# A change to a kernel

A Trainium2 kernel in raw Bass. Each change is traced through the code before it is run; then its result is given, and at the end why.

## The inputs

From the reference program:

~~~python
D_MODEL = 1024
BATCH = 1
SEQ = 1024
DEPTH = 1
MIX_WIDTH = D_MODEL
HG_HEADS = 4
HG_DK = 128
HG_DV = 128
HG_KEY_WIDTH = HG_HEADS * HG_DK
HG_VAL_WIDTH = HG_HEADS * HG_DV
HG_CHUNK = 64
ATT_HEADS = 8
ATT_KV_HEADS = 2
ATT_GROUP = ATT_HEADS // ATT_KV_HEADS
ATT_HD = 64
ATT_Q_WIDTH = ATT_HEADS * ATT_HD
ATT_KV_WIDTH = ATT_KV_HEADS * ATT_HD
WINDOW = 128
ATT_BLOCK = 128
HG_COLS = 2 * HG_KEY_WIDTH + 2 * HG_VAL_WIDTH
ATT_COLS = ATT_Q_WIDTH + 2 * ATT_KV_WIDTH
IN_COLS = HG_COLS + ATT_COLS
D_FF = 2816
CONV_W = 3
EPS = 1e-6
POOL_WINDOWS = (2, 4, 8, 16)
N_POOL_GROUPS = len(POOL_WINDOWS)
POOL_GROUP_DIM = D_MODEL // 8
POOL_W = N_POOL_GROUPS * POOL_GROUP_DIM
FOX_HEADS = 8
FOX_HEAD_DIM = 64
FOX_W = FOX_HEADS * FOX_HEAD_DIM
Q_BLOCK = 128
OFF_POOL = 0
OFF_Q = OFF_POOL + POOL_W
OFF_K = OFF_Q + FOX_W
OFF_V = OFF_K + FOX_W
OFF_F = OFF_V + FOX_W
OFF_GP = OFF_F + FOX_HEADS
OFF_GF = OFF_GP + D_MODEL
IN_W = OFF_GF + D_MODEL
N_MEM = 256
X_HEADS = 4
def setup_inputs(seed=0):
    out = dict(first_inputs(seed))
    for name, value in second_inputs(seed + 1).items():
        if name != "x":
            out[name + "_2"] = value
    return out
def setup_inputs(seed=0):
    import zlib
    import numpy as np
    out = dict(_drawn_inputs(seed))
    spreads = {}
    factors = {'b_attn': 3.208,
     'hg_norm_w': 4.715,
     'sinks': 8.0,
     'norm_ffn_w': 3.562,
     'conv_b': 4.933,
     'conv_b_2': 8.0}
    for name, (base, spread) in spreads.items():
        noise = np.random.default_rng([zlib.crc32(name.encode()), seed]).standard_normal(out[name].shape)
        drawn = base * np.exp(spread * noise) if base else spread * noise
        out[name] = __import__('jax').numpy.asarray(drawn.astype(out[name].dtype))
    for name, factor in factors.items():
        out[name] = (out[name] * factor).astype(out[name].dtype)
    return out
~~~

## The kernel

This version passes the check below. Parts that the changes do not touch are left out, as marked.

~~~python
from contextlib import ExitStack
import concourse.bass as bass
from concourse import mybir
F32 = mybir.dt.float32
F32R = mybir.dt.float32r
BF16 = mybir.dt.bfloat16
I32 = mybir.dt.int32
U8 = mybir.dt.uint8
ALU = mybir.AluOpType
ACT = mybir.ActivationFunctionType
AX = mybir.AxisListType
P = 128
T = 1024
D = 1024
KT = D // P
HALF = 512
CH = 256
DFF = 2816
FG = DFF // CH
NBLK = T // P
MEM = 256
EPS = 1e-6
NEG = -1e30
HG = 4
LEVELS = 7
HG_SCALE = 128 ** -0.5
PARAM_ROWS = [
# ... lines 28 to 34 left out
PCOL = {}
# ... lines 36 to 40 left out
N_CONSTS = 28
N_MASK_STEPS = 3
N_PARAM_DMAS = sum(len(r) for r in PARAM_ROWS)
def weight_segments(a):
    def tiles(w):
        return w.rearrange("o (k p) n -> p (o k) n", p=P)
# ... lines 47 to 84 left out
        for slot, _ in chunks:
            used[slot] += iters
    return out
def program(nc, a, out):
# ... lines 89 to 102 left out
    with ExitStack() as ctx:
# ... lines 104 to 114 left out
        UH, UHf = two_names("UH", [P, KT, T])
        UL, ULf = two_names("UL", [P, KT, T])
        raw = [sb(f"raw{s}", [P, 2048]) for s in range(2)]
        WH, WHf = two_names("WH", [P, 7680])
# ... lines 119 to 124 left out
        aL, aLf = two_names("aL", [P, 2, T])
        prm = sb("prm", [P, 4, P])
        both_ident = sb("both_ident", [P, 2 * P])
        ident, turned_ident = both_ident[:, 0:P], both_ident[:, P:2 * P]
        ones = sb("ones", [P, P])
# ... lines 130 to 132 left out
        small = sb("small", [P, 104])
        natural = sb("natural", [P, 32])
        eps, eps_squared = small[:, 0:1], small[:, 1:2]
        nsink = small[:, 8:16]
        lb = small[:, 16:20]
        omlb = small[:, 20:24]
        psink = small[:, 76:84]
        binv = small[:, 72:73]
        invt = small[:, 84:100]
        sm = small[:, 24:64]
        XTf = XT[:].rearrange("p k t -> p (k t)")
        PS = ctx.enter_context(nc.psum_tensor("PS", [P, 8, HALF], F32))
        def pair(n):
            return PS[:, 2 * n:2 * n + 2, :].rearrange("p b n -> p (b n)")
        def sc(at, n):
            return SC[:, at:at + n]
        def half(h):
            return slice(h * HALF, (h + 1) * HALF)
        def pc(name, j=0):
            t, at, _ = PCOL[name]
            return prm[:, t, at + j:at + j + 1]
        xres = dram("xres", (D, T))
        zq1 = dram("zq1", (HG * P, T))
        zf1 = dram("zf1", (HG * P, T))
# ... lines 157 to 166 left out
        mk = dram("mk", (512, MEM))
        mv = dram("mv", (MEM, 512))
# ... lines 169 to 173 left out
        consts_ready, masks_ready = sem("consts_ready"), sem("masks_ready")
# ... lines 175 to 191 left out
        class Stage:
# ... lines 193 to 197 left out
            def count(self, what, total):
                return counter(f"{type(self).__name__.lower()}_{what}", total)
# ... lines 200 to 205 left out
            def after(self, e, back=1):
                if self.index > back and not self.follows:
                    e.wait_ge(pe_stage, self.index - back)
                    e.wait_ge(act_stage, self.index - back)
                    e.wait_ge(dve_stage, self.index - back)
# ... lines 211 to 221 left out
            return (wh[slot][:].rearrange("p (k n) -> p k n", n=n), wl[slot][:].rearrange("p (k n) -> p k n", n=n))
        XN = XTf.rearrange("p (b n) -> p b n", b=NBLK)
# ... lines 224 to 239 stand in the diff
                self.e, self.b = c("half_sums0", 1), c("half_sums1", 7)
            def load(self, sp, q):
                sp.dma_start(XN[:, 2 * q:2 * q + 2, :], a["x"].rearrange("o (b p) n -> p (o b) n", p=P)[:, 2 * q:2 * q + 2, :])\
# ... lines 243 to 245 left out
            def turned(self, h, k):
                if h == 0:
                    return sc(k * HALF, HALF)
                return (aHf, aLf)[k // 4][:, k % 4 // 2, half(k % 2)]
            def keep(self, act, h):
                act.wait_ge(*self.raw_done(KT * (h + 1)))
                xs = xres.rearrange("(k p) t -> p k t", p=P)[:, :, half(h)]
                if h == 0:
                    act.dma_start(xs, sc(0, 4 * T).rearrange("p (k n) -> p k n", k=KT)).then_inc(self.stored[0].sem, 16)
# ... lines 255 to 264 stand in the diff
                for t, names in enumerate(PARAM_ROWS):
                    for name, n in names:
                        _, at, _ = PCOL[name]
                        if name == "conv_w_2a":
                            src = a["conv_w_2"].rearrange("o c (m p) -> (o c m) p", p=P)[0:88]
                        elif name == "conv_w_2b":
                            src = a["conv_w_2"].rearrange("o c (m p) -> (o c m) p", p=P)[88:132]
                        elif name == "conv_w":
                            src = a[name].rearrange("o c (m p) -> (o c m) p", p=P)
                        elif len(a[name].shape) == 1:
# ... lines 275 to 287 stand in the diff
                    act.activation(natural[:, 10 + j:10 + j + n], natural[:, j:j + n], ACT.Ln, bias=eps, scale=1.0 / D).then_inc(self.ln.sem, 1)
# ... lines 289 to 399 stand in the diff
                bound(dve.tensor_tensor(sm[:, 20:24], sm[:, 12:16], sm[:, 16:20], ALU.add), 4)
# ... lines 401 to 406 stand in the diff
                self.on_tensor, self.totals = on_tensor, [counter(name, (KT - 1) * (len(on_tensor) > 0)) for name in ("pooling_full", "pooling_hi")]
                self.phases, self.banks, self.y, self.residual, self.store = phases, banks, y, residual, store
                kinds = [kind for kind, _ in phases]
                n, split = len(phases), kinds[-1] in ("split", "turned")
# ... lines 411 to 413 left out
                self.sq, self.acc, self.sums = s("sq", KT * own), [counter(f"half_acc{h}", (KT - 1) * (own - ((h, 1) in on_tensor))) for h in range(2)], s("sums", n)
# ... lines 415 to 425 left out
            def between(self, pe, h, pos, k):
                if (h, pos, k) == (0, 0, KT - 1):
                    pe.wait_ge(*self.added(2 * KT))
                if (h, pos, k) == (0, 1, 0):
                    self.add_up_both(pe, 1)
            def buf(self, slot, h):
                return sc(slot * T + h * HALF, HALF)
            def beside(self, pe, h, slot, k):
                if (h, slot, k) == (0, 0, 5 if self.on_tensor else 2):
                    self.add_up(pe, 1, 0)
                if self.on_tensor and (h, slot) == (0, 1) and 1 <= k < 5:
                    self.total(pe, 1, (2 * k - 2, 2 * k - 1))
# ... lines 438 to 484 left out
            def squares(self, act, h, p, ks):
                for k in ks:
                    act.wait_ge(*self.xn[h](k + 1))
                    self.square(act, h, p, k, XT[:, k, half(h)])
# ... lines 489 to 513 left out
            def rstd(self, act, h, p):
                self.logarithm(act, h, p)
                self.root(act, h, p)
# ... lines 517 to 543 left out
            def keep(self, act, h):
                act.wait_ge(*self.xn[h](KT))
                act.dma_start(xres.rearrange("(k p) t -> p k t", p=P)[:, :, half(h)], XT[:, :, half(h)]).then_inc(self.stored[h].sem, 16)
# ... lines 547 to 551 left out
            def high(self, act, h, ks):
                for k in ks:
                    act.wait_ge(*self.u_ready[h](self.u0 + k + 1))
                    act.activation(UH[:, k, half(h)], self.weighted_input(h, k), ACT.Copy).then_inc(self.hi[h].sem, 1)
# ... lines 556 to 564 left out
            def low(self, dve, h, k):
                dve.wait_ge(*self.hi[h](k + 1))
                dve.tensor_tensor(UL[:, k, half(h)], self.weighted_input(h, k), UH[:, k, half(h)].bitcast(F32),
                                  ALU.subtract).then_inc(self.lo[h].sem, 1)
# ... lines 569 to 644 left out
        class FFN(Stage):
# ... lines 646 to 666 left out
            def count(self, what, total):
                return counter(self.SHARED.get(what, "ffn_" + what), total)
# ... lines 669 to 1259 left out
            def gpsimd(self, pool):
                def units(c):
                    order = self.unit_order(c)
                    def high(j):
# ... lines 1264 to 1269 left out
                    def low(j):
# ... lines 1271 to 1284 left out
                def rows(n):
# ... lines 1286 to 1293 left out
                    for j in range(5):
                        if j < 4:
                            cols = slice(j * HALF, (j + 1) * HALF)
                            pool.tensor_copy(wh[slot][:, cols], raw[n % 2][:, cols]).then_inc(self.rows_hi.sem, 1)
                        if j:
                            cols = slice((j - 1) * HALF, j * HALF)
                            pool.wait_ge(*self.rows_hi(4 * n + j))
                            ins = pool.tensor_tensor(wl[slot][:, cols], raw[n % 2][:, cols], wh[slot][:, cols].bitcast(F32), ALU.subtract)
                    ins.then_inc(self.rows_ready.sem, 1)
# ... lines 1303 to 1306 left out
            def held(self):
                return {self.SLOTS[n % 3]: self.chunk_done(n) for n in range(self.CHUNKS - 3, self.CHUNKS)}
        class First(Stage):
            follows = True
# ... lines 1311 to 1316 stand in the diff
            def __init__(self, name, enter):
                self.enter = enter
                super().__init__(name)
            @staticmethod
            def parts(what):
                return 1 if what in ("mk", "mv") else 4
            @staticmethod
            def beside(h):
                return range(8) if h < HG - 1 else (0, 1, 2, 3, 5)
            def setup(self):
# ... lines 1327 to 1335 stand in the diff
                for what, _, seg, pos in self.CHUNKS:
                    at += self.parts(what)
                    release(seg, pos, self.q_full, at, 0)
                self.m_full, self.m_hi, self.m_lo = c("half_acc1", KT), c("half_hi0", KT), c("half_lo0", KT)
# ... lines 1340 to 1370 left out
                self.es = c("join_res1", 16)
                self.wQ = [self.b, self.k, self.q, self.v]
# ... lines 1373 to 1379 stand in the diff
                return self.M[l % 2][:, 0:HALF]
            def upper(self, l):
                return self.M[l % 2][:, HALF:T]
            def first_tiles(self, pe):
                for h in range(2):
                    for pos in range(2):
                        if h == 0:
                            pe.wait_ge(w_ready[pos], use("in1_fq", pos, 0) + 2)
                        H, L = weights(pos, KT)
# ... lines 1389 to 1397 stand in the diff
                    slot = segments[seg][1][pos][0]
# ... lines 1399 to 1405 stand in the diff
                            tokens = (2 * part, 2 * part + 1)
                        elif what == "mv":
# ... lines 1408 to 1428 left out
                        mm.then_inc(self.q_full.sem, 1)
# ... lines 1430 to 1439 stand in the diff
                        tr = pe.transpose(self.memory_tile(k)[:, b * P:(b + 1) * P], MN[:, b, k * P:(k + 1) * P], ident[:])
                    tr.then_inc(self.m_full.sem, 1)
            def memory_tile(self, k):
                return PS[:, 2 + k % 6, 0:MEM]
            def sums(self, pe, h):
                pe.wait_ge(*self.sq(h + 1))
# ... lines 1446 to 1452 left out
                def c(t, n):
                    return t[:, n * P:(n + 1) * P]
# ... lines 1455 to 1501 left out
            SPREAD = 3
# ... lines 1503 to 1506 left out
            def turn_values(self, pe):
                pe.wait_ge(*self.vz_done)
# ... lines 1509 to 1511 left out
                mm.then_inc(self.wV_turned.sem, 1)
            def window(self, pe, products):
                def scores(u):
# ... lines 1515 to 1519 left out
                        pe.wait_ge(*self.pr(HG * 8))
# ... lines 1521 to 1527 stand in the diff
                        r, t = i // 2, i % 2
                        rows = slice(r * 64, (r + 1) * 64)
                        mm = pe.matmul(self.scores_at(u)[:, i * CH:i * CH + nk * P], self.wQ[2 * g + t][rows, b * P:(b + 1) * P],
                                       self.wK[g][rows, k0 * P:(k0 + nk) * P], start=True, stop=True)
                    mm.then_inc(self.s_full.sem, 1)
                def turn(u):
# ... lines 1534 to 1536 left out
                    for j in range(nk):
                        for i in range(4):
                            tr = pe.transpose(PS[:, 2 + j, i * P:(i + 1) * P], self.wP[u % 3][:, i * CH + j * P:i * CH + (j + 1) * P], ident[:])
                    tr.then_inc(self.pt_full.sem, 1)
# ... lines 1541 to 1580 left out
            def scalar(self, act):
                uses, stored = [0] * 4, {}
                battn = PCOL["b_attn"][1]
                def store(j, dst, z, name):
# ... lines 1585 to 1630 stand in the diff
                                    store(j, {"f": zf1, "g": zg1, "q": zq1, "a": aq1}[what][rows, :], z, what + str(f))
                                elif what == "v":
                                    store(j, vt[:, 2 * part - 2:2 * part + 2, i * CH:(i + 1) * CH], z.rearrange("p (t n) -> p t n", t=4), f"v{i}{part // 2}")
                                elif what == "mk":
                                    store(j, mk[i * CH:(i + 1) * CH, :].rearrange("(f p) n -> p f n", p=P), o.rearrange("p (f n) -> p f n", f=2), "mk")
                                elif what == "mv":
# ... lines 1637 to 1643 stand in the diff
                        act.wait_ge(*stored[name])
                    act.dma_start(dst, src).then_inc(loaded.sem, 16)
                def load_rows(dst, src, h, loaded, what):
# ... lines 1647 to 1655 left out
                for n in range(self.AHEAD):
                    if n == 1:
                        for k in range(KT):
                            act.wait_ge(*self.m_full(k + 1))
                            if k == 0:
                                act.wait_ge(*self.enter.stored[1](32))
# ... lines 1662 to 1674 left out
                def squares(h):
                    act.wait_ge(*self.oo(h + 1))
                    if h:
                        act.wait_ge(*self.o_stored(16 * h))
                    act.activation(self.o, pair(3), ACT.Square).then_inc(self.sq.sem, 1)
# ... lines 1680 to 1766 left out
                def turned(u):
# ... lines 1768 to 1774 left out
                def high(u):
                    g, b = u // 8, u % 8
                    act.wait_ge(*self.wo_full(u + 1))
                    act.activation(UH[:, 4 + 2 * g:6 + 2 * g, b * P:(b + 1) * P], PS[:, 6 + u % 2, 0:CH].rearrange("p (t n) -> p t n", t=2),
                                   ACT.Copy).then_inc(self.wo_hi.sem, 1)
                for t in range(16 + 4):
# ... lines 1781 to 1786 left out
                    if t in self.HEADS_AT:
                        h = self.HEADS_AT.index(t)
                        act.wait_ge(*self.o_loaded(16))
                        act.activation(UH[:, h, :], ULf[:, h, :], ACT.Copy).then_inc(self.o_hi.sem, 1)
                    if t == 1:
                        root(last)
                    if t == 4:
                        act.wait_ge(*self.n2(HG))
                        act.activation(UH[:, last, :], self.o, ACT.Copy).then_inc(self.hi.sem, 1)
# ... lines 1796 to 1803 left out
                        act.dma_start(ULf[:, 0:last, :], o1.rearrange("(k p) t -> p k t", p=P)).then_inc(self.o_loaded.sem, 16)
# ... lines 1805 to 1810 stand in the diff
                                             op0=ALU.mult, op1=ALU.subtract).then_inc(self.m_lo.sem, 1)
# ... lines 1812 to 1826 left out
                def head_step(h, p):
# ... lines 1828 to 1836 left out
                    def decayed(l):
                        m = 64 >> l
                        _, e1 = halves(self.E[l % 2], m)
                        _, q1 = halves(self.q, m)
                        k, e0 = (t.rearrange("p (i a g h m) -> p i a g h m", a=2, h=2, m=m, i=NBLK // 2) for t in (self.k, self.E[l % 2]))
                        low = self.lower(l).rearrange("p (i g h m) -> p i g h m", h=2, m=m, i=NBLK // 2)
# ... lines 1843 to 1904 left out
                    if p == 7:
                        dve.wait_ge(*self.kv(h + 1))
                        for n in range(NBLK - 1):
                            s0, s1 = slice(n * P, (n + 1) * P), slice((n + 1) * P, (n + 2) * P)
                            if n == 0:
                                dve.tensor_copy(self.S[:, s1], pair(3)[:, s0]).then_inc(self.st.sem, 1)
                            else:
                                dve.wait_ge(*self.st(h * 7 + n))
                                dve.scalar_tensor_tensor(out=self.S[:, s1], in0=self.S[:, s0], scalar=self.ends[:, n:n + 1],
                                                         in1=pair(3)[:, s0], op0=ALU.mult, op1=ALU.add).then_inc(self.st.sem, 1)
# ... lines 1915 to 1920 stand in the diff
                    nk = self.window_keys(u % 8)[1]
# ... lines 1922 to 1951 left out
                def low(u):
                    g, b = u // 8, u % 8
                    dve.wait_ge(*self.wo_hi(u + 1))
                    t = UL[:, 4 + 2 * g:6 + 2 * g, b * P:(b + 1) * P]
                    dve.tensor_tensor(t, PS[:, 6 + u % 2, 0:CH].rearrange("p (t n) -> p t n", t=2),
                                      UH[:, 4 + 2 * g:6 + 2 * g, b * P:(b + 1) * P].bitcast(F32), ALU.subtract).then_inc(self.wo_lo.sem, 1)
                last = HG - 1
                for t in range(16 + 4):
                    if t < 16:
# ... lines 1961 to 1966 stand in the diff
                        gated(last)
                    if t == 5:
                        dve.wait_ge(*self.hi(1))
                        dve.tensor_tensor(UL[:, last, :], self.o, UH[:, last, :].bitcast(F32), ALU.subtract).then_inc(self.lo.sem, 1)
                    if 0 <= t - 4 < 16:
                        low(t - 4)
                    if t - 1 in self.HEADS_AT:
                        h = self.HEADS_AT.index(t - 1)
                        dve.wait_ge(*self.o_hi(h + 1))
                        dve.tensor_tensor(UL[:, h, :], ULf[:, h, :], UH[:, h, :].bitcast(F32), ALU.subtract).then_inc(self.o_lo.sem, 1)
        class Second(Stage):
# ... lines 1978 to 1980 left out
            AHEAD = 3
# ... lines 1982 to 2298 left out
            def high(self, act, gs):
                for g in gs:
                    act.activation(UH[:, g, :], XTf[:, g * T:(g + 1) * T], ACT.Copy).then_inc(self.hi.sem, 1)
# ... lines 2302 to 2321 left out
                def done(ins):
                    n[0] += 1
                    ins.then_inc(self.pool_steps.sem, 1)
                    dve.wait_ge(*self.pool_steps(n[0]))
# ... lines 2326 to 2434 left out
                def high(k):
                    if k % 2 == 0:
                        act.wait_ge(*second.turned_loaded[1 + k // 2](16))
                    act.activation(UH[:, 4 + k, :], (aHf, aLf)[k // 2][:, k % 2, :], ACT.Copy).then_inc(second.hi.sem, 1)
# ... lines 2439 to 2452 left out
                def low(k):
                    dve.wait_ge(*second.hi(4 + k + 1))
                    dve.tensor_tensor(UL[:, 4 + k, :], (aHf, aLf)[k // 2][:, k % 2, :], UH[:, 4 + k, :].bitcast(F32), ALU.subtract).then_inc(second.lo.sem, 1)
# ... lines 2456 to 2694 left out
                def turned(g):
                    act.wait_ge(*self.pt_full(2 * g + 2))
                    if g >= 1:
                        act.wait_ge(*self.o_full(g))
                    act.activation(self.PT[g // 4][0], PS[:, 4, :], ACT.Copy).then_inc(self.pt0.sem, 1)
                def high(g):
                    act.wait_ge(*self.o_full(g + 1))
                    act.activation(UH[:, g % 4, half(g // 4)], PS[:, 7, :], ACT.Copy).then_inc(self.o_hi.sem, 1)
# ... lines 2703 to 2791 left out
                def turned(g):
                    dve.wait_ge(*self.pt_full(2 * g + 2))
                    if g >= 1:
                        dve.wait_ge(*self.o_full(g))
                    dve.tensor_copy(self.PT[g // 4][1], PS[:, 5, :]).then_inc(self.pt1.sem, 1)
                def low(g):
                    dve.wait_ge(*self.o_hi(g + 1))
                    dve.tensor_tensor(UL[:, g % 4, half(g // 4)], PS[:, 7, :], UH[:, g % 4, half(g // 4)].bitcast(F32),
                                      ALU.subtract).then_inc(self.o_lo.sem, 1)
# ... lines 2801 to 2902 left out
            def rstd(self, act, b):
                act.wait_ge(*self.sq(2 * b + 2))
                act.wait_ge(*self.ln(b + 4 if b < 4 else 2 * b + 1))
                act.activation(natural[:, 24 + b:25 + b], natural[:, 2 * b + 1:2 * b + 2], ACT.Ln, bias=natural[:, 16 + b:17 + b], scale=1.0 / D).then_inc(self.ln.sem, 1)
                act.wait_ge(*self.ln(b + 5 if b < 4 else 2 * b + 2))
                act.activation(natural[:, 16 + b:17 + b], natural[:, 24 + b:25 + b], ACT.Exp, scale=-0.5).then_inc(self.rstd_ready.sem, 1)
# ... lines 2909 to 2931 left out
        enter = Enter("enter")
        first = First("first", enter)
# ... lines 2934 to 3084 left out
~~~

## The check

Each version is built for the chip and then run in the instruction-level simulator with its race detector on. The run must end, and the outputs must be finite and agree with the reference within bounds. A version can fail by a data race, a semaphore race, a deadlock, NaN or inf, wrong values, a read of memory that it has not written, or a refusal by the build. The simulator fills memory that was never written with NaN and refuses most reads of bytes that still belong to an earlier tile. The race detector takes semaphore waits and drains, with what follows from them, as order. Queue order serves between TensorE's matmuls and transposes, except in the row-tile case below; on another engine it does not order a compute instruction's write after an earlier compute instruction's read, whatever the distance. It also counts as data races, when nothing orders them, two engines on one PSUM bank and 32-partition quadrant, reads included; two matmuls from different row tiles of one tiling mode into one bank and quadrant; and two Pool instructions in which different Q7 cores both read or both write the same 16 partitions, the cores being counted from each operand's start partition. A wait on an engine's compute instruction covers its earlier compute instructions. Most reads of SBUF or PSUM bytes last written under another tensor's name are refused, padding included.

## Change 1, to the kernel above

~~~diff
--- before.py
+++ after.py
@@ -224,16 +224,20 @@
         MN = sc(4 * T, 2 * T).rearrange("p (b n) -> p b n", b=2)
         PR = ULf[:, 7, half(1)]
         MJ = XN[:, 0, :]
+        RS = WHf[:, 3 * 2048:3 * 2048 + T]
         UM = tuple(t[:].rearrange("p a (b n) -> p (a b) n", n=MEM) for t in (aH, aL))
         mem_loaded = counter("attend_loaded1", 16)
         class Enter(Stage):
             def setup(self):
                 c = counter
-                self.prm_loaded, self.p_full, self.v = self.count("prm_loaded", 16 * (N_PARAM_DMAS + 2)), self.count("p_full", 1), self.count("v", 0)
+                self.prm_loaded, self.p_full, self.p_done = self.count("prm_loaded", 16 * (N_PARAM_DMAS + 1)), self.count("p_full", 1), c("half_ln1", 1)
+                self.mix_loaded, self.mix_full, self.mix_done = c("hgrn_v_loaded", 16), c("join_full", 1), c("half_u0", 1)
+                self.diagonal, self.rows_full, self.rows_done = c("half_sq1", NBLK), c("half_acc1", 1), c("half_rstd1", 2)
+                self.mix = sm[:, 32:40]
                 self.x_loaded = [c(f"project_z_stored{q}", 16) for q in range(4)]
-                self.sq, self.ln, self.rs = c("half_sq0", 10), c("half_ln0", 3), c("half_rstd0", 3)
-                self.raw_full, self.raw_done = c("join_full", 2 * KT), c("join_free", 2 * KT)
-                self.by_act, self.by_dve = c("half_u0", 4), c("half_u1", 6)
+                self.sq, self.ln, self.rs = c("half_sq0", 10), c("half_ln0", 2), c("half_rstd0", 2)
+                self.raw_done = c("join_free", 2 * KT)
+                self.by_dve = c("half_u1", 2)
                 self.x_full = c("half_acc0", 2 * KT)
                 self.hi, self.lo = [c(f"half_hi{h}", KT) for h in range(2)], [c(f"half_lo{h}", KT) for h in range(2)]
                 self.stored = [c(f"half_stored{h}", 16 + 16 * h) for h in range(2)]
@@ -255,10 +259,8 @@
                     return
                 for j, t in enumerate((aHf, aLf)):
                     act.dma_start(xs[:, 4 * j:4 * j + 4, :], t[:].rearrange("p a (b n) -> p (a b) n", b=2)).then_inc(self.stored[1].sem, 16)
-            def raw_bank(self, h, k):
-                return k % 4 if h == 0 else 1 + 2 * (k % 2)
             def bank(self, h, k):
-                return 4 + k % 4 if h == 0 else (5, 7, 1, 3, 5, 7, 5, 7)[k]
+                return ((1, 3, 5, 7, 1, 3, 5, 7), (5, 7, 1, 3, 5, 7, 5, 7))[h][k]
             def scalar(self, act):
                 prow = PR.rearrange("p (t n) -> p t n", t=4)
                 act.wait_ge(consts_ready, 1)
@@ -275,13 +277,13 @@
                             src = a[name].rearrange("(m p) -> m p", p=P)
                         else:
                             src = a[name].rearrange("o (m p) -> (o m) p", p=P)[0:n]
-                        act.dma_start(prow[at:at + n, t, :], src).then_inc(self.prm_loaded.sem, 16)
+                        act.dma_start(prow[at:at + n, t, :], src).then_inc((self.mix_loaded if name == "norm_mix_w" else self.prm_loaded).sem, 16)
                 act.dma_start(small[0:1, 64:72], a["sinks"]).then_inc(self.prm_loaded.sem, 16)
                 act.dma_start(small[0:8, 72:73], a["b_forget_2"].rearrange("o n -> n o")).then_inc(self.prm_loaded.sem, 16)
                 def square(x, j):
-                    if j >= 3:
-                        act.wait_ge(*self.sq(j - 2))
-                    unused = UHf[:, 2 * (j % 3):2 * (j % 3) + 2, half(1)]
+                    if j >= 2:
+                        act.wait_ge(*self.sq(j - 1))
+                    unused = UHf[:, 4 + 2 * (j % 2):6 + 2 * (j % 2), half(1)]
                     act.activation(unused, x.rearrange("p (a n) -> p a n", a=2), ACT.Square, accum_out=natural[:, j:j + 1]).then_inc(self.sq.sem, 1)
                 def rstd(g, j, n):
                     act.wait_ge(*self.sq(j + n))
@@ -289,111 +291,112 @@
                     act.wait_ge(*self.ln(g + 1))
                     act.activation(natural[:, 20 + j:20 + j + n], natural[:, 10 + j:10 + j + n], ACT.Exp, scale=-0.5).then_inc(self.rs.sem, 1)
                     act.wait_ge(*self.rs(g + 1))
-                act.wait_ge(consts_ready, N_CONSTS)
-                for h in range(2):
-                    for b in range(4 * h, 4 * h + 4):
+                def squares(bs):
+                    for b in bs:
                         if b % 2 == 0:
                             act.wait_ge(*self.x_loaded[b // 2](16))
                         square(XN[:, b, :], b)
-                    rstd(h, 4 * h, 4)
-                    act.wait_ge(*self.raw_full(KT * (h + 1)))
-                    for b in (4 * h + 2, 4 * h + 3):
-                        act.activation(XN[:, b, :], XN[:, b, :], ACT.Copy, scale=natural[:, 20 + b:21 + b]).then_inc(self.by_act.sem, 1)
-                    self.keep(act, h)
-                    for k in range(KT):
+                def high(h, ks):
+                    for k in ks:
                         act.wait_ge(*self.x_full(KT * h + k + 1))
-                        act.activation(UH[:, k, half(h)], PS[:, self.bank(h, k), :], ACT.Copy, scale=pc("norm_mix_w", k))\
+                        act.activation(UH[:, k, half(h)], PS[:, self.bank(h, k), :], ACT.Copy, scale=self.mix[:, k:k + 1])\
                            .then_inc(self.hi[h].sem, 1)
+                act.wait_ge(consts_ready, N_CONSTS)
+                act.wait_ge(*self.mix_done(1))
+                high(0, range(KT))
+                squares((0, 1))
+                self.keep(act, 0)
+                squares((2, 3))
+                high(1, (0, 1))
+                squares((4, 5))
+                high(1, (2, 3))
+                squares((6, 7))
+                rstd(0, 0, NBLK)
+                high(1, range(4, KT))
+                self.keep(act, 1)
                 act.wait_ge(*mem_loaded(16))
                 for b in range(2):
                     act.activation(MJ, MN[:, b, :], ACT.Square, accum_out=natural[:, 8 + b:9 + b]).then_inc(self.sq.sem, 1)
                     act.wait_ge(*self.sq(9 + b))
-                rstd(2, 8, 2)
+                rstd(1, 8, 2)
                 act.wait_ge(*self.b(3))
                 act.activation(sm[:, 12:20], sm[:, 4:12], ACT.Exp).then_inc(self.e.sem, 1)
-            def raw_tiles(self, pe, h, ks):
+            def tiles(self, pe, h, ks):
                 for k in ks:
                     if k == 0:
                         for q in (2 * h, 2 * h + 1):
                             pe.wait_ge(*self.x_loaded[q](16))
                     if h == 0 and k >= 4:
-                        pe.wait_ge(*self.raw_done(k - 3))
+                        pe.wait_ge(*self.lo[0](k - 3))
                     if h == 1:
-                        pe.wait_ge(*self.raw_done(KT + max(0, k - 1)))
-                    for b in range(4):
-                        tr = pe.transpose(PS[:, self.raw_bank(h, k), b * P:(b + 1) * P], XN[:, 4 * h + b, k * P:(k + 1) * P], ident[:])
-                    tr.then_inc(self.raw_full.sem, 1)
-            def scaled_tiles(self, pe, h, ks):
-                for k in ks:
-                    if k == 0:
-                        pe.wait_ge(*self.by_act(2 * h + 2))
-                        pe.wait_ge(*self.by_dve(2 * h + 2))
-                    if k >= 4:
-                        pe.wait_ge(*self.lo[h](k - 1 if (h, k // 2) == (1, 3) else k - 3))
+                        pe.wait_ge(*(self.lo[0](min(7 + k, KT)) if k < 4 else self.lo[1](k - 3 if k < 6 else k - 1)))
                     for b in range(4):
                         tr = pe.transpose(PS[:, self.bank(h, k), b * P:(b + 1) * P], XN[:, 4 * h + b, k * P:(k + 1) * P], ident[:])
                     tr.then_inc(self.x_full.sem, 1)
             def tensor(self, pe):
                 pe.wait_ge(consts_ready, N_CONSTS)
-                self.raw_tiles(pe, 0, range(KT))
-                pe.wait_ge(*self.prm_loaded(16 * (N_PARAM_DMAS + 2)))
+                pe.wait_ge(*self.mix_loaded(16))
+                pe.transpose(PS[:, 6, 0:KT], PR[0:KT, 0:P], ident[0:KT, 0:KT]).then_inc(self.mix_full.sem, 1)
+                self.tiles(pe, 0, range(KT))
+            def params(self, pe):
+                pe.wait_ge(*self.prm_loaded(16 * (N_PARAM_DMAS + 1)))
+                pe.wait_ge(*self.mix_done(1))
                 for t in range(4):
                     pe.transpose(PS[:, 6, t * P:(t + 1) * P], PR[:, t * P:(t + 1) * P], ident[:])
-                pe.matmul(PS[:, 7, 0:8], ones[0:1, :], small[0:1, 64:72], start=True, stop=True).then_inc(self.p_full.sem, 1)
-                self.raw_tiles(pe, 1, (0, 1))
-                self.scaled_tiles(pe, 0, range(KT))
-            def between(self, pe, pos, k):
-                if pos == 0 and k in (1, 3, 5):
-                    self.raw_tiles(pe, 1, (k + 1, k + 2))
-                if (pos, k) == (1, 1):
-                    self.scaled_tiles(pe, 1, range(4))
-                if (pos, k) == (1, 5):
-                    self.scaled_tiles(pe, 1, (4, 5))
-                if (pos, k) == (1, 7):
-                    self.scaled_tiles(pe, 1, (6, 7))
+                pe.matmul(PS[:, 4, 0:8], ones[0:1, :], small[0:1, 64:72], start=True, stop=True).then_inc(self.p_full.sem, 1)
+            def rows(self, pe):
+                pe.wait_ge(*self.diagonal(NBLK))
+                pe.wait_ge(*self.lo[1](KT))
+                for x in range(2):
+                    mm = pe.matmul(PS[:, 5 + 2 * x, :], ones[:], RS[:, half(x)], start=True, stop=True)
+                mm.then_inc(self.rows_full.sem, 1)
+            def between(self, pe, h, pos, k):
+                if (h, pos, k) == (0, 0, 3):
+                    self.tiles(pe, 1, (0, 1))
+                if (h, pos, k) == (0, 0, 4):
+                    self.params(pe)
+                if (h, pos, k) == (0, 0, 5):
+                    self.tiles(pe, 1, (2, 3))
+                if (h, pos, k) == (0, 1, 1):
+                    self.tiles(pe, 1, (4, 5))
+                if (h, pos, k) == (0, 1, 3):
+                    self.tiles(pe, 1, (6,))
+                if (h, pos, k) == (0, 1, 5):
+                    self.tiles(pe, 1, (7,))
+                if (h, pos, k) == (1, 0, 3):
+                    self.rows(pe)
             def vector(self, dve):
-                n = [0]
-                def done(ins):
-                    n[0] += 1
-                    ins.then_inc(self.v.sem, 1)
-                    dve.wait_ge(*self.v(n[0]))
+                def split(h, ks):
+                    for k in ks:
+                        dve.wait_ge(*self.hi[h](k + 1))
+                        dve.tensor_copy(self.turned(h, k), PS[:, self.bank(h, k), :]).then_inc(self.raw_done.sem, 1)
+                        dve.scalar_tensor_tensor(out=UL[:, k, half(h)], in0=PS[:, self.bank(h, k), :], scalar=self.mix[:, k:k + 1],
+                                                 in1=UH[:, k, half(h)].bitcast(F32), op0=ALU.mult, op1=ALU.subtract).then_inc(self.lo[h].sem, 1)
                 dve.wait_ge(consts_ready, N_CONSTS)
-                def raw(h, ks):
-                    for k in ks:
-                        if h == 1 and k == 0:
-                            dve.wait_ge(masks_ready, N_MASK_STEPS + 1)
-                        dve.wait_ge(*self.raw_full(KT * h + k + 1))
-                        dve.tensor_copy(self.turned(h, k), PS[:, self.raw_bank(h, k), :]).then_inc(self.raw_done.sem, 1)
-                def scale(h):
-                    dve.wait_ge(*self.rs(h + 1))
-                    for b in (4 * h, 4 * h + 1):
-                        dve.tensor_scalar(XN[:, b, :], XN[:, b, :], natural[:, 20 + b:21 + b], None, ALU.mult).then_inc(self.by_dve.sem, 1)
-                def low(h):
-                    for k in range(KT):
-                        dve.wait_ge(*self.hi[h](k + 1))
-                        dve.scalar_tensor_tensor(out=UL[:, k, half(h)], in0=PS[:, self.bank(h, k), :], scalar=pc("norm_mix_w", k),
-                                                 in1=UH[:, k, half(h)].bitcast(F32), op0=ALU.mult, op1=ALU.subtract).then_inc(self.lo[h].sem, 1)
-                raw(0, range(KT))
+                dve.wait_ge(*self.mix_full(1))
+                dve.tensor_copy(self.mix, PS[:, 6, 0:KT]).then_inc(self.mix_done.sem, 1)
+                dve.wait_ge(*self.mix_done(1))
+                split(0, range(KT))
+                dve.wait_ge(masks_ready, N_MASK_STEPS + 1)
+                split(1, (0, 1))
                 dve.wait_ge(*self.p_full(1))
-                done(dve.tensor_copy(prm[:].rearrange("p t n -> p (t n)"), PS[:, 6, :]))
-                dve.tensor_scalar(nsink, PS[:, 7, 0:8], -1.0, None, ALU.mult)
-                dve.tensor_scalar(psink, PS[:, 7, 0:8], 1.0, None, ALU.mult)
-                raw(1, (0, 1))
-                scale(0)
-                low(0)
-                raw(1, range(2, KT))
-                dve.wait_ge(*self.raw_full(2 * KT))
-                scale(1)
-                low(1)
+                dve.tensor_copy(prm[:].rearrange("p t n -> p (t n)"), PS[:, 6, :])
+                dve.tensor_scalar(nsink, PS[:, 4, 0:8], -1.0, None, ALU.mult)
+                dve.tensor_scalar(psink, PS[:, 4, 0:8], 1.0, None, ALU.mult).then_inc(self.p_done.sem, 1)
+                split(1, range(2, KT))
+                dve.wait_ge(*self.rs(1))
+                for b in range(NBLK):
+                    dve.tensor_scalar(RS[:, b * P:(b + 1) * P], ident[:], natural[:, 20 + b:21 + b], None, ALU.mult).then_inc(self.diagonal.sem, 1)
                 _, at, _ = PCOL["lb_logits"]
                 l0, l1 = prm[:, 0, at:at + 4], prm[:, 0, at + 4:at + 8]
                 def bound(ins, n):
                     ins.then_inc(self.b.sem, 1)
                     dve.wait_ge(*self.b(n))
+                dve.wait_ge(*self.p_done(1))
                 bound(dve.tensor_tensor(sm[:, 0:4], l0, l1, ALU.max), 1)
                 bound(dve.tensor_tensor(sm[:, 4:8], l0, sm[:, 0:4], ALU.subtract), 2)
                 bound(dve.tensor_tensor(sm[:, 8:12], l1, sm[:, 0:4], ALU.subtract), 3)
-                dve.wait_ge(*self.rs(3))
+                dve.wait_ge(*self.rs(2))
                 for b in range(2):
                     dve.tensor_scalar(MN[:, b, :], MN[:, b, :], natural[:, 28 + b:29 + b], None, ALU.mult).then_inc(self.by_dve.sem, 1)
                 dve.wait_ge(*self.e(1))
@@ -401,6 +404,9 @@
                 bound(dve.reciprocal(sm[:, 24:28], sm[:, 20:24]), 5)
                 bound(dve.tensor_tensor(lb, sm[:, 12:16], sm[:, 24:28], ALU.mult), 6)
                 bound(dve.tensor_tensor(omlb, sm[:, 16:20], sm[:, 24:28], ALU.mult), 7)
+                dve.wait_ge(*self.rows_full(1))
+                for x in range(2):
+                    dve.tensor_copy(RS[:, half(x)], PS[:, 5 + 2 * x, :]).then_inc(self.rows_done.sem, 1)
         class HalfNorm:
             def __init__(self, phases, banks, y=None, residual=None, store=False, on_tensor=(), kept=False):
                 self.kept = kept
@@ -1311,6 +1317,7 @@
             CHUNKS = (("v", 0, "in1_v_mk", 0), ("mk", 0, "in1_v_mk", 1), ("mk", 1, "mem", 0), ("mv", 0, "mem", 1), ("mv", 1, "mem_g", 0),
                       ("g", 0, "mem_g", 1), ("f", 1, "in1_fq2", 0), ("q", 1, "in1_fq2", 1), ("v", 1, "in1_vg2", 0), ("g", 1, "in1_vg2", 1),
                       ("a", 0, "in1_a_kv", 0), ("kv", 0, "in1_a_kv", 1), ("a", 1, "in1_a2", 0))
+            FEATURES = ("f", "q", "g", "a", "kv")
             AHEAD = 8
             STEPS = 9
             HEADS_AT = (9, 11, 13)
@@ -1327,9 +1334,28 @@
                 c = counter
                 n = sum(self.parts(what) for what, _, _, _ in self.CHUNKS)
                 self.n = n
-                self.h_full, self.h_done = c("project_full", 4), c("project_z_done", 4)
-                self.q_full, self.q_done = c("projecttokens_full", n), c("projecttokens_free", n)
+                self.tile_list = [(what, i, part) for what, i, _, _ in self.CHUNKS for part in range(self.parts(what))]
+                by_vector = [what in self.FEATURES for what, _, _ in self.tile_list]
+                by_scalar = [what != "q" for what, _, _ in self.tile_list]
+                self.h_full, self.h_scaled, self.h_done = c("project_full", 4), c("join_full", 4), c("project_z_done", 2)
+                self.q_full, self.q_done = c("projecttokens_full", n), c("projecttokens_free", sum(by_scalar))
+                self.q_scaled = c("projecttokens_scaled", sum(by_vector))
                 self.zst = [c(f"project_z_stored{j}", 16 * uses) for j, uses in enumerate((2, 2, 11, 10))]
+                self.scaled = [self.q_scaled(sum(by_vector[:m + 1])) for m in range(n)]
+                self.acted = [self.q_done(sum(by_scalar[:m + 1])) for m in range(n)]
+                self.freed = [self.scaled[m] if by_vector[m] else self.acted[m] for m in range(n)]
+                self.places, uses, tile = [], [1] * 4, 0
+                for m, (what, i, part) in enumerate(self.tile_list):
+                    if m < self.AHEAD:
+                        j = tile if tile < 4 else tile - 2
+                        z = sc(j * T, T)
+                    else:
+                        j, z = 2 + tile % 2, aLf[:, tile % 2, :]
+                    self.places.append((j, z, self.zst[j](16 * uses[j]) if part % 2 == 0 and uses[j] else None))
+                    if what in ("mk", "mv") or part % 2:
+                        tile += 1
+                        if what != "kv" or part == 1:
+                            uses[j] += 1
                 release("in1_fq", 0, self.h_full, 2, 0)
                 release("in1_fq", 1, self.h_full, 4, 0)
                 at = 0
@@ -1373,7 +1399,7 @@
                 self.wK = [self.KE, self.KET]
                 self.wV = self.E[0]
                 self.vz = aLf[:, 1, :]
-                self.vz_done = self.q_done(36)
+                self.vz_done = self.acted[self.tile_list.index(("kv", 0, 3))]
                 self.wP = [self.E[1], self.M[1], self.ST]
                 self.wPT = [[sc((3 + j) * T + i * HALF, HALF) for i in range(2)] for j in range(2)]
             def lower(self, l):
@@ -1389,9 +1415,12 @@
                         for k in range(KT):
                             if pos == 0:
                                 pe.wait_ge(*self.enter.lo[h](max(k + 1, 4) if h else k + 1))
+                            if (h, pos, k) == (0, 1, 0):
+                                pe.wait_ge(*self.enter.p_done(1))
+                            if (h, pos, k) == (1, 1, 0):
+                                pe.wait_ge(*self.enter.rows_done(2))
                             half_tiles(pe, H, L, (0, 1), k, KT, h, (4 * pos + h, 4 * pos + 2 + h), self.h_full if h else None)
-                            if h == 0:
-                                self.enter.between(pe, pos, k)
+                            self.enter.between(pe, h, pos, k)
             def products(self, pe):
                 n = 0
                 for what, _, seg, pos in self.CHUNKS:
@@ -1399,7 +1428,7 @@
                     pe.wait_ge(w_ready[slot], use(seg, pos, 0) + 2)
                     H, L = weights(slot, KT)
                     for part in range(self.parts(what)):
-                        pe.wait_ge(*(self.q_done(n - 1) if n >= 2 else self.h_done(1)))
+                        pe.wait_ge(*(self.freed[n - 2] if n >= 2 else self.h_scaled(1)))
                         bank = PS[:, n % 2, :]
                         tokens, u = (), (UH, UL)
                         if what == "v":
@@ -1430,10 +1459,10 @@
                         n += 1
                         yield
             def memory_tiles(self, pe):
-                pe.wait_ge(*self.enter.by_dve(6))
+                pe.wait_ge(*self.enter.by_dve(2))
                 for k in range(KT):
                     if k in (0, 2, 4):
-                        pe.wait_ge(*self.h_done(k // 2 + 2))
+                        pe.wait_ge(*self.h_scaled(k // 2 + 2))
                     if k >= 6:
                         pe.wait_ge(*self.m_lo(k - 5))
                     for b in range(2):
@@ -1521,7 +1550,8 @@
                     elif u <= self.SPREAD:
                         pe.wait_ge(*self.mx(u))
                     elif u == self.SPREAD + 1:
-                        pe.wait_ge(*self.q_done(self.n))
+                        pe.wait_ge(*self.freed[self.n - 2])
+                        pe.wait_ge(*self.freed[self.n - 1])
                     else:
                         pe.wait_ge(*self.mx(u - 1))
                     for i in range(4):
@@ -1585,46 +1615,44 @@
                     act.dma_start(dst, z).then_inc(self.zst[j].sem, 16)
                     uses[j] += 16
                     stored[name] = self.zst[j](uses[j])
-                for j, (z, func, scale) in enumerate(((zf1, ACT.Sigmoid, 1.0), (zf1, ACT.Sigmoid, 1.0), (zq1, ACT.Copy, HG_SCALE), (zq1, ACT.Copy, HG_SCALE))):
-                    if j == 0:
-                        act.wait_ge(*self.enter.stored[0](16))
-                    act.wait_ge(*self.h_full(j + 1))
-                    act.activation(sc(j * T, T), pair(j), func, scale=scale).then_inc(self.h_done.sem, 1)
-                    act.wait_ge(*self.h_done(j + 1))
+                for j, z in enumerate((zf1, zf1, zq1, zq1)):
+                    act.wait_ge(*self.h_scaled(j + 1))
+                    if j < 2:
+                        act.activation(sc(j * T, T), sc(j * T, T), ACT.Sigmoid).then_inc(self.h_done.sem, 1)
+                        act.wait_ge(*self.h_done(j + 1))
                     store(j, z[(j % 2) * P:(j % 2 + 1) * P, :], sc(j * T, T), "ffqq"[j] + str(j % 2))
                 def evacuations():
-                    n, tile = 0, 0
+                    n = 0
                     for what, i, seg, pos in self.CHUNKS:
                         for part in range(self.parts(what)):
-                            if n < self.AHEAD:
-                                j = tile if tile < 4 else tile - 2
-                                z = sc(j * T, T)
-                            else:
-                                j, z = 2 + tile % 2, aLf[:, tile % 2, :]
+                            j, z, emptied = self.places[n]
                             first = part % 2 == 0
-                            if first and uses[j]:
-                                act.wait_ge(*self.zst[j](uses[j]))
-                            if what == "a" and i == 1 and part == 2:
-                                act.wait_ge(*self.wV_turned(1))
-                            act.wait_ge(*self.q_full(n + 1))
                             o, ps = z[:, half(part % 2)], PS[:, n % 2, :]
                             f = 2 * i + part // 2
+                            if what in self.FEATURES:
+                                act.wait_ge(*self.scaled[n])
+                            else:
+                                if emptied:
+                                    act.wait_ge(*emptied)
+                                act.wait_ge(*self.q_full(n + 1))
                             if what == "f":
-                                e = act.activation(o, ps, ACT.Sigmoid)
+                                act.activation(o, o, ACT.Sigmoid).then_inc(self.q_done.sem, 1)
                             elif what == "g":
-                                e = act.activation(o, ps, ACT.Silu)
-                            elif what == "q":
-                                e = act.activation(o, ps, ACT.Copy, scale=HG_SCALE)
+                                act.activation(o, o, ACT.Silu).then_inc(self.q_done.sem, 1)
                             elif what == "a":
-                                e = act.activation(o, ps, ACT.Identity, bias=prm[:, 0, battn + f:battn + f + 1])
+                                act.activation(o, o, ACT.Identity, bias=prm[:, 0, battn + f:battn + f + 1]).then_inc(self.q_done.sem, 1)
                             elif what == "kv":
-                                e = act.activation(o, ps, ACT.Identity, bias=pc("b_attn", 4 + part // 2))
-                            else:
-                                e = act.activation(o, ps, ACT.Copy)
-                            e.then_inc(self.q_done.sem, 1)
+                                act.activation(o, o, ACT.Identity, bias=pc("b_attn", 4 + part // 2)).then_inc(self.q_done.sem, 1)
+                            elif what == "v":
+                                for y in range(2):
+                                    b = 2 * part + y
+                                    e = act.activation(o[:, y * CH:(y + 1) * CH], ps[:, y * CH:(y + 1) * CH], ACT.Copy, scale=natural[:, 20 + b:21 + b])
+                                e.then_inc(self.q_done.sem, 1)
+                            elif what != "q":
+                                act.activation(o, ps, ACT.Copy).then_inc(self.q_done.sem, 1)
                             n += 1
                             if what in ("mk", "mv") or not first:
-                                act.wait_ge(*self.q_done(n))
+                                act.wait_ge(*self.acted[n - 1])
                                 rows = slice(f * P, (f + 1) * P)
                                 vt = v1.rearrange("(t p) n -> p t n", p=P)
                                 if what in ("f", "g", "q", "a"):
@@ -1637,7 +1665,6 @@
                                     store(j, mv[:, i * CH:(i + 1) * CH].rearrange("(t p) n -> p t n", p=P), o.rearrange("p (t n) -> p t n", t=2), "mv")
                                 elif part == 1:
                                     store(j, ak1[:, :], z, "k")
-                                tile += 1
                             yield
                 def load(dst, src, loaded, *names):
                     for name in names:
@@ -1805,6 +1832,33 @@
             def columns(self, what, u):
                 return sm[:, what * 8 + (u % 2) * 4:what * 8 + (u % 2) * 4 + 4]
             def vector(self, dve):
+                dve.wait_ge(*self.enter.rows_done(2))
+                dve.wait_ge(*self.enter.stored[0](16))
+                for j in range(4):
+                    dve.wait_ge(*self.h_full(j + 1))
+                    if j < 2:
+                        dve.tensor_tensor(sc(j * T, T), pair(j), RS, ALU.mult).then_inc(self.h_scaled.sem, 1)
+                    else:
+                        dve.scalar_tensor_tensor(out=sc(j * T, T), in0=pair(j), scalar=HG_SCALE, in1=RS, op0=ALU.mult, op1=ALU.mult)\
+                           .then_inc(self.h_scaled.sem, 1)
+                def scaled_tiles():
+                    for n, (what, i, part) in enumerate(self.tile_list):
+                        if what in self.FEATURES:
+                            _, z, emptied = self.places[n]
+                            o, ps, r = z[:, half(part % 2)], PS[:, n % 2, :], RS[:, half(part % 2)]
+                            if emptied:
+                                dve.wait_ge(*emptied)
+                            if (what, i, part) == ("a", 1, 2):
+                                dve.wait_ge(*self.wV_turned(1))
+                            dve.wait_ge(*self.q_full(n + 1))
+                            if what == "q":
+                                dve.scalar_tensor_tensor(out=o, in0=ps, scalar=HG_SCALE, in1=r, op0=ALU.mult, op1=ALU.mult).then_inc(self.q_scaled.sem, 1)
+                            else:
+                                dve.tensor_tensor(o, ps, r, ALU.mult).then_inc(self.q_scaled.sem, 1)
+                        yield
+                scaled = scaled_tiles()
+                for n in range(self.AHEAD):
+                    next(scaled)
                 for k in range(KT):
                     dve.wait_ge(*self.m_hi(k + 1))
                     dve.scalar_tensor_tensor(out=UM[1][:, k, :], in0=self.memory_tile(k), scalar=pc("mem_g_2", k), in1=UM[0][:, k, :].bitcast(F32),
@@ -1915,6 +1969,8 @@
                 for h in range(HG):
                     for p in range(self.STEPS):
                         head_step(h, p)
+                        if p - 1 in self.beside(h):
+                            next(scaled)
                 band = bmask[:, 0:2, :].rearrange("p a n -> p (a n)")
                 def maximum(u):
                     g = u // 8
@@ -1961,6 +2017,8 @@
                         maximum(t)
                     if 0 <= t - 1 < 16:
                         divide(t - 1)
+                    if t < self.SPREAD:
+                        next(scaled)
                     if t == 2:
                         normed(last)
                     if t == 3:
~~~

### Trace

1. Hunks in order.
- `RS`: a new view, `WHf` columns 6144..7167.
- `Enter.setup`: new counters `p_done`, `mix_*`, `diagonal` (8), `rows_full`, `rows_done` (2); `mix = sm[:, 32:40]`; `ln`, `rs`, `by_dve` drop to 2.
- `raw_bank` is removed; `bank` uses odd banks only.
- The `norm_mix_w` DMA moves to `mix_loaded`; the Square junk output moves to `UHf` 4..7, half 1.
- Enter scalar, tensor, vector: one transpose pass of unscaled x; new `params`, `rows`, `split`; rstd broadcast into `RS`.
- `First`: `FEATURES`, `h_scaled`, `q_scaled`, `scaled/acted/freed`, `places`, `vz_done`.
- PE waits change in `first_tiles`, `products`, `memory_tiles`, `scores`.
- ACT evacuation works in place; "v" is scaled per token.
- DVE gains four `pair(j)` scalings and `scaled_tiles`, stepped in three loops.

2. Counts. `prm_loaded` loses one DMA: N−1+2 = N+1, matching `16 * (N_PARAM_DMAS + 1)`. `sq` gets 8+2 = 10. `rstd` runs twice. Tiles: 4+1+1+1+1+8·4 = 40. `next(scaled)` calls: 8 + (8+8+8+5) + 3 = 40, since p−1 spans −1..7. `PR[0:KT, 0:P]` assumes `norm_mix_w` sits at t=0, row 0; `PARAM_ROWS` is left out.

3. Is a transpose bank overwritten while still read? In `split` the copy waits `hi[h](k+1)`, so ACT has left the bank, and `lo` sits on the later DVE instruction, covering the copy.
- h=0: k=4 (bank 1) waits `lo[0](1)`; k=7 (bank 7) waits `lo[0](4)`.
- h=1: k=0 (bank 5, last h=0 k=6) waits `lo[0](7)`; k=1 (bank 7) `lo[0](8)`; k=2,3 (banks 1,3) `lo[0](8)`.
- h=1: k=4,5 wait `lo[1](1)`, `(2)`; k=6 (bank 5, last k=4) `lo[1](5)`; k=7 `lo[1](6)`.
Each reuse is met exactly or with margin.

4. Even banks and `rows`. The Trainium skill, "PSUM — Partial Sum Buffer", counts any two engines on one bank and quadrant as a collision. Bank 6: mix transpose, DVE copy after `mix_full(1)`, `params` after `mix_done(1)`. `half_tiles` uses banks 0,2 then 4,6 for h=0; `(0, 1, 0)` waits `p_done(1)`, carried by the last of the three DVE reads. For h=1, banks 1,3 wait `lo[1](4)`, covering k=2,3. `rows` writes 5,7 after `lo[1](KT)`; `(1, 1, 0)` waits `rows_done(2)`. No overlap remains.

5. Junk output. `square` j waits `sq(j-1)`, covering j−2 on the same slots. `high(1, range(4, KT))` rewrites slots 4..7 under `UH` after `rstd(0, 0, NBLK)` waited `sq(8)`; `high(1,(0..3))` touches other slots. `MJ` overwrites `XN[:, 0]` after `sq(8)` and `x_full(16)`. `UL[:, 7, half(1)]` aliases `PR`; DVE passed `p_full(1)` before k=7.

6. First reads of new names. `mix` is `small[:, 56:64]`, clear of `sm[:, 0:28]`; ACT and DVE both wait `mix_done(1)`. `prm` is read by DVE after `p_done(1)` and by ACT after `b(3)`, which follows it. `RS` is written in eight 128-column blocks under `WHf` after `rs(1)`, read by PE after `diagonal(8)`, rewritten after `rows_full(1)`, read again after `rows_done(2)`. Operands are fp32, N=512, one bank each, one PSUM input per DVE instruction.

7. Values. `RS[k, bP+n] = ident[k,n]·rstd[k,b]`; ones.T @ RS gives each column its token's rstd on every partition. Feature tiles hold tokens along the free axis, half `part % 2`, matching `r`. Sigmoid, Silu and bias come after the scaling. "v" tiles hold token blocks `2*part`, `2*part+1` on partitions, matching `natural[:, 20+b]`. `rstd(1, 8, 2)` writes 18:20 and 28:30, leaving 20:28 intact. The stored residual stays unscaled x.

8. Can Enter stall? DVE `split(1,(0,1))` needs `x_full(9,10)`, issued at (0,0,3) after `lo[0](8)`, which DVE posts earlier. `p_full` comes at (0,0,4). Tile k=6 needs `lo[1](5)`, hence `hi[1](5)`, behind `rstd`, which needs only `x_loaded`. `rows_done` sits behind `rs(2)` and `e(1)`; ACT reaches these after `raw_done(16)`, `mem_loaded` and `b(3)`, none of which waits on PE beyond `x_full(16)`. The issue point of the memory load is left out.

9. Removed ACT wait on `stored[0](16)`. DVE is now the writer of `sc(j*T, T)` and carries that wait; ACT follows through `h_scaled(j+1)`. `products` n=0,1 wait `h_scaled(1)` (banks 0,1). `memory_tiles` k=0,2,4 wait `h_scaled(2,3,4)` for banks 2-3, 4-5, 6-7.

10. `places` against the old loop. `uses` starts at 1 per slot for the four early stores. Tiles 0..5 give j = 0,1,2,3,2,3, so uses 2,2,3,3. Tiles 6..21 alternate: eight more on j=2 (11), eight on j=3 less the unstored kv part 3 (10). This equals `(2, 2, 11, 10)`. Part 1 has no `emptied` wait, yet the same engine passed it at part 0.

11. Tile hand-over.
- n=8 (g): DVE writes `aLf[:, 0]` after `q_full(9)`, past the mv matmuls on `UM`; `stored[1](32)` precedes through `m_hi`.
- n=16,17 (q): ACT waits `scaled[n]`, then stores; `acted[17]` = 16 is already met.
- n=20 (v): PE waits `scaled[18]`; n=22 waits `acted[20]` = 17, posted by the second activation.
- kv part 3 is n=35; `acted[35]` = 36−4 = 32, the old `q_done(36)` point.
- n=38 waits `wV_turned(1)`, which follows `vz_done`.
- `scores` at u=4 waits `freed[38]` and `freed[39]`, both banks.

12. Shared semaphore names. `join_full`: PE posts 1, DVE waits for it, then posts 4. `half_acc1`: `rows_full` then `m_full`, both PE, set up in that order. `hgrn_v_loaded`: one DMA in flight, complete before ACT passes `mix_done(1)`. No wait has two possible sources. The body of `counter` is left out.

13. Left out and undecidable: whether a weight slot or a `First` buffer uses `WH` 6144..7167 before tile 39 is scaled; and where PE and ACT step their generators relative to DVE's `next(scaled)`, which decides a cycle in the head and window loops.

14. Weighing. Every printed bank reuse, count and first read closes. The riskiest new access is `RS`, closed in print by `pe.wait_ge(*self.diagonal(NBLK))`, `dve.wait_ge(*self.rows_full(1))` and `dve.wait_ge(*self.enter.rows_done(2))`; next is the reuse of banks 5 and 7, closed by the wait at `(1, 1, 0)`. The residual risks are a later writer of the `RS` bytes (race) and the unprinted interleaving (deadlock). On the printed lines the version is expected to pass.

Verdict before the run: it passes the check (chance of passing: 60 in 100).

### Result

The version passed the check. It also gave the right result on a Trainium2 chip.

## Why change 1 passed

A near version failed with a data race:

~~~text
PsumBankConflict: PSUM bank conflict (core 0): Activation READ(PS) and the earlier DVE READ(PS) both use PSUM bank 1, partitions 0-31, and nothing orders them: the earlier instruction is DVE instruction #2 and engine Activation is only synchronized with DVE instructions through #1.
Prior Instruction I-20662 : DVE TensorCopy wait:S[half_acc0]>=1 out=[dt.float32@SC_set:[[6144, 128], [1, 512]]] in=[dt.float32@PS_set+512:[[4096, 128], [1, 512]]]  update:S[join_free]++1
[cut]
~~~

From that version to this one:

~~~diff
--- before.py
+++ after.py
@@ -369,7 +369,6 @@
                 def split(h, ks):
                     for k in ks:
-                        dve.wait_ge(*self.x_full(KT * h + k + 1))
+                        dve.wait_ge(*self.hi[h](k + 1))
                         dve.tensor_copy(self.turned(h, k), PS[:, self.bank(h, k), :]).then_inc(self.raw_done.sem, 1)
-                        dve.wait_ge(*self.hi[h](k + 1))
                         dve.scalar_tensor_tensor(out=UL[:, k, half(h)], in0=PS[:, self.bank(h, k), :], scalar=self.mix[:, k:k + 1],
                                                  in1=UH[:, k, half(h)].bitcast(F32), op0=ALU.mult, op1=ALU.subtract).then_inc(self.lo[h].sem, 1)
~~~

The change merges two transpose passes into one, so ACT (`high`) and DVE (`split`) now read the same bank, `PS[:, self.bank(h, k), :]`. Before, the DVE copy had its own `raw_bank`, and `low` waited on `hi[h](k + 1)`.

The deciding rule is in the check and in the Trainium skill, "PSUM — Partial Sum Buffer": two engines must not use one bank and 32-partition quadrant unordered, reads included. The page reports, as measured, a collision error and wrong data for ScalarE-read against VectorE-read, so page and message agree.

The line that keeps it right is `dve.wait_ge(*self.hi[h](k + 1))` at the top of `split`. `hi` is posted by ACT's activation on that bank, which itself waited on `x_full`. The order is therefore PE write, ACT read, both DVE reads, then PE reuse through `lo`.

The near version let the copy wait on `x_full` alone. The message matches: I-20662 waits `half_acc0>=1` (`x_full`), updates `join_free` (`raw_done`) and reads `PS_set+512`, bank 1, which is `bank(0, 0)`. ACT is synchronized only through DVE #1, likely the `mix` copy by `mix_done(1)`, and nothing ties it to #2. The near version on a chip: not run.

The trace in hindsight. The forecast was right. Step 3 decided it: "the copy waits `hi[h](k+1)`, so ACT has left the bank". Step 14 ranked `RS` riskiest, while the near version broke in `split`.

Step 8 is false in "`rstd`, which needs only `x_loaded`": ACT reaches it only after `raw_done(8)` in `keep(act, 0)` and `x_full(12)` in `high(1, (2, 3))`; both come before tile k=6, so no cycle forms. The counts 40, (2, 2, 11, 10), 16, 17 and 32 recount correctly.

Steps 2, 8, 11, 12 and 13 rested on left-out lines (`PARAM_ROWS`, the memory load, `m_hi`, `counter`, `WH` users). The pass settles both doubts of step 13, and the chip's right result supports the `norm_mix_w` position.

To carry over. When a change makes ScalarE and VectorE read the same TensorE output in one PSUM bank and 32-partition quadrant, check that the second reader's first access is ordered after the first reader's, as by a wait on the first reader's semaphore; both waiting only on that TensorE write does not order them.
